# A change to a kernel

A Trainium2 kernel in raw Bass for eight cores. Each change is traced through the code before it is run; then its result is given, and at the end why.

## The inputs

From the reference program:

~~~python
D_MODEL = 1024
BATCH = 1
SEQ = 1024
DEPTH = 2
GRID_W = 64
CTX_LEN = 256
N_MIXERS = 4
ATT_HEADS = 8
ATT_DK = 64
ATT_DV = 2 * ATT_DK
ATT_QK_WIDTH = ATT_HEADS * 2 * ATT_DK
ATT_WIDTH = ATT_HEADS * ATT_DV
Q_BLOCK = 128
ROPE_BASE = 10000.0
CONF_WIDTH = D_MODEL
CONF_KW = 31
SC_WIDTH = D_MODEL
SC_KW = 3
POOL_WIDTH = D_MODEL
POOL_WINDOWS = (2, 4, 8, 16)
POOL_GROUP = POOL_WIDTH // len(POOL_WINDOWS)
DEEPNORM_ALPHA = (2 * DEPTH) ** 0.25
DEEPNORM_BETA = (8 * DEPTH) ** -0.25
LN_EPS = 1e-5
kernel_name = "hybrid_interleaved_diffusion_block"
_drawn_inputs = setup_inputs
def setup_inputs(seed: int = 0) -> dict:
    key = jax.random.key(seed)
    ks = iter(jax.random.split(key, 64))
    nrm = lambda shape, s: jax.random.normal(next(ks), shape, jnp.float32) * s
    nA, nB, nC, nD = (_layers_of_kind(k) for k in range(N_MIXERS))
    D = D_MODEL
    return {
        "x": nrm((BATCH, SEQ, D), 1.0),
        "c": nrm((BATCH, D), 1.0),
        "ctx": nrm((BATCH, CTX_LEN, D), 1.0),
        "c_ctx": nrm((D,), 1.0),
        "mod_w": nrm((DEPTH, D, 3 * D), D ** -0.5),
        "mod_b": nrm((DEPTH, 3 * D), 0.02),
        "ln_g": 1.0 + nrm((DEPTH, D), 0.05),
        "ln_b": nrm((DEPTH, D), 0.02),
        "attn_w_in": nrm((nA, D, 2 * ATT_QK_WIDTH + 2 * ATT_WIDTH), D ** -0.5),
        "attn_w_out": nrm((nA, ATT_WIDTH, D), ATT_WIDTH ** -0.5 * DEEPNORM_BETA),
        "attn_lambda_q1": nrm((nA, ATT_DK), 0.1),
        "attn_lambda_k1": nrm((nA, ATT_DK), 0.1),
        "attn_lambda_q2": nrm((nA, ATT_DK), 0.1),
        "attn_lambda_k2": nrm((nA, ATT_DK), 0.1),
        "attn_subln_g": 1.0 + nrm((nA, ATT_DV), 0.05),
        "conf_w_in": nrm((nB, D, 3 * CONF_WIDTH), D ** -0.5),
        "conf_dw_w": nrm((nB, CONF_KW, CONF_WIDTH), CONF_KW ** -0.5),
        "conf_dw_b": nrm((nB, CONF_WIDTH), 0.02),
        "conf_ln_g": 1.0 + nrm((nB, CONF_WIDTH), 0.05),
        "conf_ln_b": nrm((nB, CONF_WIDTH), 0.02),
        "conf_w_out": nrm((nB, CONF_WIDTH, D), CONF_WIDTH ** -0.5 * DEEPNORM_BETA),
        "sc_w_in": nrm((nC, D, 4 * SC_WIDTH), D ** -0.5),
        "sc_conv_w": nrm((nC, SC_KW, SC_WIDTH), SC_KW ** -0.5),
        "sc_w_out": nrm((nC, SC_WIDTH, D), SC_WIDTH ** -0.5 * DEEPNORM_BETA),
        "pool_w_in": nrm((nD, D, 2 * POOL_WIDTH), D ** -0.5),
        "pool_w_group": nrm((nD, len(POOL_WINDOWS), POOL_GROUP, POOL_GROUP), POOL_GROUP ** -0.5),
        "pool_scale": 1.0 + nrm((nD, POOL_WIDTH), 0.1),
        "pool_w_out": nrm((nD, POOL_WIDTH, D), POOL_WIDTH ** -0.5 * DEEPNORM_BETA),
    }
def setup_inputs(seed=0):
    import zlib
    import numpy as np
    out = dict(_drawn_inputs(seed))
    spreads = {}
    factors = {'mod_b': 5.643,
     'attn_lambda_q1': 200.0,
     'attn_lambda_q2': 45.952,
     'attn_lambda_k2': 23.464,
     'attn_subln_g': 8.0,
     'conf_dw_b': 8.0,
     'conf_ln_g': 8.0,
     'conf_ln_b': 29.984}
    for name, (base, spread) in spreads.items():
        noise = np.random.default_rng([zlib.crc32(name.encode()), seed]).standard_normal(out[name].shape)
        drawn = base * np.exp(spread * noise) if base else spread * noise
        out[name] = __import__('jax').numpy.asarray(drawn.astype(out[name].dtype))
    for name, factor in factors.items():
        out[name] = (out[name] * factor).astype(out[name].dtype)
    return out
~~~

## The kernel

This version passes the check below. Parts that the changes do not touch are left out, as marked.

~~~python
import math
from contextlib import ExitStack
import concourse.bass as bass
from concourse import mybir
F32 = mybir.dt.float32
F32R = mybir.dt.float32r
ALU = mybir.AluOpType
ACT = mybir.ActivationFunctionType
AX = mybir.AxisListType
CORES = 8
P = 128
D = 1024
KT = D // P
L = 1024
LC = 256
LT = L + LC
HEADS = 8
DK = 64
DV = 128
BANK = 512
KEYT = LT // P
CONF_KW = 31
PAD = (CONF_KW - 1) // 2
OWN = L // CORES
WIN = OWN + 2 * PAD
QROWS = WIN // 2
# ... lines 27 to 30 left out
RMS_SHRINK = 2.0 ** -30
MASK_HALF_SWAP = list(range(16, 32)) + list(range(16))
V_MODB, V_LNG, V_LNB, V_DWB, V_CLNG, V_CLNB, V_SUBG = 0, 48, 64, 80, 88, 96, 104
V_N = 105
PAIR = 2 * DV
VHALF = KEYT // 2
VRING = 3 * VHALF
SCORES = 4
OUT_BANKS = (0, 1, 2, 5)
T_GROUPS = [(0, 3), (3, 3), (6, 3), (9, 1)]
LATE_MOD = [(0, j) for j in range(2 * KT, 3 * KT)] + [(1, j) for j in range(3 * KT)]
MOD_PER_SLOT = 5
# ... lines 43 to 51 stand in the diff
        self.nc, self.stack, self.tag = nc, stack, tag
        self.sem_stack = stack if sems is None else sems
    def sb(self, name, shape, dt=F32):
        return self.stack.enter_context(self.nc.sbuf_tensor(f"{self.tag}_{name}", shape, dt))
# ... lines 56 to 59 left out
    def sems(self, names):
        return [self.sem(n) for n in names.split()]
class Keep:
    pass
# ... lines 64 to 75 stand in the diff
    return 1 if h == 1 else h // 2 if h % 2 == 0 and h > 2 else 0
def kv_order():
    order = [("k", 0), ("v", 0, 0), ("v", 0, 1), ("k", 1)]
    for h in range(1, HEADS):
        if values_due(h):
            order += [("v", values_due(h), 0), ("v", values_due(h), 1)]
        if h < HEADS - 1:
            order.append(("k", h + 1))
    return order
def attention(nc, io, keep, ps, sems):
    UNITS, KV = unit_order(), kv_order()
    RING = 3
    FIRST_RING = 2 * RING
# ... lines 89 to 91 left out
    with ExitStack() as stack:
        m = Memory(nc, stack, "at", sems)
# ... lines 94 to 108 left out
        turned = m.sb("turned", [P, LT])
        rope_q = m.sb("rope_q", [P, 2, WIN])
# ... lines 111 to 114 left out
        row_c = m.sb("row_c", [P, D])[:]
# ... lines 116 to 118 left out
        mean_w = m.sb("mean_w", [P, P])
        c_cols = m.sb("c_cols", [P, KT, 2])
        shift = m.sb("shift", [P, KT, 2])
        mod0 = m.sb("mod0", [P, KT, 2, 2])
        lam_in = m.sb("lam_in", [P, 4, DK])
        lam = m.sb("lam", [P, 6])
# ... lines 125 to 130 left out
        with ExitStack() as early:
            more_unit = Memory(nc, early, "st").sb("more_unit", [P, RING, D])
        prob = m.sb("prob", [P, 3, LT])
        a_t = m.sb("a_t", [P, 2, 3 * WIN])
        rope = keep.work.rearrange("p (a n) -> p a n", a=2)
        res = keep.res
        row_ctx = v[:, 0:D // PAIR, :].rearrange("p a n -> p (a n)")
# ... lines 138 to 151 stand in the diff
            "k_ready k_copied k_swapped k_sin k_cos k_roped k_hi_done k_lo_done")
        (v_ready, v_copied) = m.sems("v_ready v_copied")
        (q_ready, q_copied, q_swapped, q_mul, q_roped, q_hi_done, q_lo_done) = m.sems(
            "q_ready q_copied q_swapped q_mul q_roped q_hi_done q_lo_done")
        (s_ready, peak_done, exp_done, weighed, scaled, diff_done) = m.sems(
            "s_ready peak_done exp_done weighed scaled diff_done")
        (t_ready, t_copied_act, t_copied_dve, pv_step, sq_done, mean_ready, std_done, rms_done, normed) = m.sems(
            "t_ready t_copied_act t_copied_dve pv_step sq_done mean_ready std_done rms_done normed")
        z_ready, z_done, late_silu, early_gated, gated, last_gated = m.sems(
            "z_ready z_done late_silu early_gated gated last_gated")
        gate_done = m.sem("gate_done")
        keep.v_ready, keep.z_done, keep.gate_done = v_ready, z_done, gate_done
# ... lines 164 to 168 left out
        def first_tile(kt, which):
            n = 2 * kt + 1 - which
            slot = n % FIRST_RING
            return unit[:, slot, :] if slot < RING else more_unit[:, slot - RING, :]
        def wait_first(eng, kt, which):
# ... lines 174 to 180 stand in the diff
            return (p * KEYT + tile) % VRING
    def on_sync(sp):
        def load_first(kt, which):
            n = 2 * kt + 1 - which
            if n >= FIRST_RING:
                old = kt - FIRST_RING // 2
# ... lines 187 to 194 stand in the diff
            n = at_unit[u]
            if n < RING:
# ... lines 197 to 204 stand in the diff
                    sp.wait_ge(mod_used, old[1] + 1)
                elif old[0] == "q":
                    sp.wait_ge(q_ready, old[1] + 1)
                else:
                    sp.wait_ge(z_ready, old[1] + 1)
            src = {"mod": lambda: io["mod_t"][u[1]], "q": lambda: io["w_f"][u[1]],
                   "z": lambda: io["w_f"][HEADS + u[1]]}[u[0]]()
            sp.dma_start(unit[:, n % RING, :], src).then_inc(unit_in[n % RING], 16)
        def load_kv(u):
            n = at_kv[u]
            if n >= 2:
                sp.wait_ge(kv_lo, n - 1)
            src = io["w_k"][u[1]] if u[0] == "k" else io["w_v"][u[1], u[2]]
            sp.dma_start(kv_raw[:, n % 2, :], src).then_inc(kv_in[n % 2], 16)
        sp.dma_start(c_cols[:], io["c_cols"]).then_inc(c_in, 16)
# ... lines 220 to 246 stand in the diff
            for n in late_mods(h):
                if n == late_mods(h)[0] + 2:
                    if h == 1:
                        load_kv(("v", 1, 1))
                    if h < HEADS - 1:
# ... lines 252 to 259 stand in the diff
        for t in range(EARLY_Z, HEADS):
            load_unit(("z", t))
    def on_tensor(pe):
        def key_step(kt):
            w = slice(kt * P, (kt + 1) * P)
            for part, (wt, h) in enumerate(((wk_hi, h_hi), (wk_hi, h_lo), (wk_lo, h_hi))):
                for bank, at, n in ((3, 0, BANK), (4, BANK, BANK), (5, L, LC)):
                    last = nc.tensor.matmul(ps[:, bank, 0:n], wt[:, w], h[:, kt, at:at + n],
                                            start=(kt == 0 and part == 0), stop=(kt == KT - 1 and part == 2))
            return last
        def value_step(kt, tile, out, opens=True):
            cols = slice(kt % 4 * PAIR, (kt % 4 + 1) * PAIR)
            tok = slice(tile * P, (tile + 1) * P)
            for part, (h, w) in enumerate(((h_hi, wv_hi), (h_hi, wv_lo), (h_lo, wv_hi))):
                last = nc.tensor.matmul(out, h[:, kt, tok], w[:, kt // 4, cols],
                                        start=(kt == 0 and part == 0 and opens), stop=(kt == KT - 1 and part == 2),
                                        skip_group_check=not opens)
            return last
        def window_product(out, u, src):
            wait_unit(pe, u)
            for kt in range(KT):
                last = nc.tensor.matmul(out, unit_tile(u)[:, kt * P:(kt + 1) * P], src[:, kt, :],
                                        start=kt == 0, stop=kt == KT - 1)
            return last
        def scores(g, s, banks=(0, 1, 2), free=None):
# ... lines 285 to 295 left out
            for bank, at, n in zip(banks, (0, BANK, L), (BANK, BANK, LC)):
                for first, q in ((True, q_a), (False, q_b)):
                    last = nc.tensor.matmul(ps[0:QROWS, bank, 0:n], q[:, mp, rows], k_s[:, mp, at:at + n],
# ... lines 299 to 304 left out
        def transposes(g, tg):
            at, n = T_GROUPS[tg]
# ... lines 307 to 311 left out
            for k in range(n):
                for i in range(2):
                    last = nc.tensor.transpose(
                        ps[:, 3 + tg % 2, k * WIN + i * QROWS:k * WIN + (i + 1) * QROWS],
                        prob[0:QROWS, i, (at + k) * P:(at + k + 1) * P], ident[0:QROWS, 0:QROWS])
            last.then_inc(t_ready, 1)
        def product_v(g, tg):
            at, n = T_GROUPS[tg]
            pe.wait_ge(t_copied_act if tg % 2 == 0 else t_copied_dve, 2 * g + tg // 2 + 1)
            for k in range(n):
                key = at + k
                cols = slice(g % 2 * DV, (g % 2 + 1) * DV)
                last = nc.tensor.matmul(ps[:, 7, 0:WIN], v[:, v_slot(g // 2, key), cols],
                                        a_t[:, tg % 2, k * WIN:(k + 1) * WIN],
                                        start=key == 0, stop=key == KEYT - 1)
            last.then_inc(pv_step, 1)
        def attend(g, before=None, between=None, late=None):
            if before is not None:
                before()
            if g + 1 < HEADS:
                queries(g + 1)
            transposes(g, 0)
            transposes(g, 1)
            if between is not None:
                between()
# ... lines 337 to 343 stand in the diff
                pe.wait_ge(v_copied, 3 * (g + 1) + 1)
            product_v(g, 1)
            transposes(g, 3)
            if late is not None:
                late()
            if g % 2 == 0 and g > 0:
                pe.wait_ge(v_copied, 3 * (g + 1) + 2)
            product_v(g, 2)
            if g % 2 == 0 and g > 0:
                pe.wait_ge(v_copied, 3 * (g + 1) + 3)
            product_v(g, 3)
        def queries(h):
# ... lines 356 to 362 stand in the diff
            bank, tiles = value_bank(h, f), ((0, 1), (2, 3), (4,))[f]
# ... lines 364 to 371 stand in the diff
            else:
                pe.wait_ge(v_copied, 3 * h + (1 if f == 2 else 0))
            for n, tile in enumerate(tiles):
                for kt in range(KT):
                    last = value_step(kt, half * VHALF + tile, ps[:, bank, n * PAIR:(n + 1) * PAIR])
            last.then_inc(v_ready, 1)
        def early_z(t):
# ... lines 379 to 435 stand in the diff
                scores(g, s)
                if s == 0 and g > 0:
                    mean(g - 1)
# ... lines 439 to 445 stand in the diff
                for kt in KEY_STEPS[s]:
# ... lines 447 to 455 stand in the diff
        def late_z(t):
            bank = 6 if t % 2 == 1 else 7
            if t == EARLY_Z:
                pe.wait_ge(v_copied, 3 * HEADS)
            elif t == EARLY_Z + 1:
                pe.wait_ge(normed, g)
            else:
                pe.wait_ge(z_done, t - 1)
            window_product(ps[:, bank, 0:WIN], ("z", t), h_win).then_inc(z_ready, 1)
        scores(g, 0, LAST_BANKS[0])
        mean(g - 1)
        pe.wait_ge(q_copied, HEADS)
        pe.wait_ge(v_copied, 3 * HEADS)
# ... lines 469 to 480 left out
        pe.wait_ge(z_done, HEADS - 1)
# ... lines 482 to 488 left out
    def on_scalar(act):
# ... lines 490 to 518 left out
        def value_copy(h, f):
            act.wait_ge(v_ready, 3 * h + f + 1)
            if h > 2:
                act.wait_ge(pv_step, 4 * (h - 1))
            tile, n = ((0, 2), (2, 2), (4, 1))[f]
            to = v_slot(h // 2, h % 2 * VHALF + tile)
            bank = value_bank(h, f)
            nc.scalar.activation(v[:, to:to + n, :], ps[:, bank, 0:n * PAIR].rearrange("p (t c) -> p t c", t=n),
                                 ACT.Copy).then_inc(v_copied, 1)
        def query_copy(h):
            act.wait_ge(q_ready, h + 1)
            if h > 0:
                act.wait_ge(q_roped, h)
            nc.scalar.activation(q_raw[:], ps[:, 5, 0:WIN], ACT.Copy, scale=DK ** -0.5).then_inc(q_copied, 1)
        def query_high(h):
            act.wait_ge(q_roped, h + 1)
            if h > 0:
                act.wait_ge(s_ready, 4 * h)
            for q, to, mp in ((q_a, 0, 0), (q_a, 1, 1), (q_b, 1, 0), (q_b, 0, 1)):
                nc.scalar.activation(q[to * DK:(to + 1) * DK, mp, :], q_turned[mp * DK:(mp + 1) * DK, :],
                                     ACT.Copy).then_inc(q_hi_done, 1)
        def last_exponential(s):
# ... lines 541 to 547 left out
            nc.scalar.activation(into, ps[0:QROWS, first:first + 3, :].rearrange("p b n -> p (b n)")[:, 0:LT], ACT.Exp,
                                 bias=peak[0:QROWS, s:s + 1],
                                 accum_out=total[0:QROWS, s:s + 1]).then_inc(exp_done, 1)
# ... lines 551 to 556 left out
        def exponential(g, s):
# ... lines 558 to 563 left out
            nc.scalar.activation(prob[0:QROWS, buf, :],
                                 ps[0:QROWS, 0:3, :].rearrange("p b n -> p (b n)")[:, 0:LT], ACT.Exp,
                                 bias=peak[0:QROWS, s:s + 1],
                                 accum_out=total[0:QROWS, s:s + 1]).then_inc(exp_done, 1)
        def copy_transposed(g, tg):
            n = T_GROUPS[tg][1]
            act.wait_ge(t_ready, 4 * g + tg + 1)
            if tg >= 2:
                act.wait_ge(pv_step, 4 * g + tg - 1)
            elif g > 0:
                act.wait_ge(pv_step, 4 * g)
            nc.scalar.activation(a_t[:, tg % 2, 0:n * WIN], ps[:, 3 + tg % 2, 0:n * WIN],
                                 ACT.Copy).then_inc(t_copied_act, 1)
# ... lines 577 to 581 left out
        def root(g):
# ... lines 583 to 585 left out
            nc.scalar.activation(rms[:], ps[:, 7, WIN:2 * WIN], ACT.Sqrt, bias=eps_shrunk[:],
                                 scale=RMS_SHRINK).then_inc(std_done, 1)
        def filler(h, f):
            if h > 2:
                value_copy(h, f)
# ... lines 591 to 614 stand in the diff
            act.wait_ge(x_in[kt], 16)
            for a, cols in ((0, slice(0, L)), (1, slice(L, LT))):
                nc.scalar.activation(x_t[:, kt, cols], x_t[:, kt, cols], ACT.Identity, scale=mod0[:, kt, 1, a:a + 1],
                                     bias=mod0[:, kt, 0, a:a + 1]).then_inc(h_done, 1)
# ... lines 619 to 644 stand in the diff
                root(g - 1)
            for s in range(SCORES):
                exponential(g, s)
                if s == 0 and values_due(h):
                    for half in range(2):
                        split_high(("v", values_due(h), half))
            key_copy(h)
            if h < HEADS - 1:
                split_high(("k", h + 1))
            filler(h, 0)
# ... lines 655 to 666 stand in the diff
        root(g - 1)
        last_exponential(0)
        last_exponential(1)
# ... lines 670 to 674 left out
        copy_transposed(g, 0)
        late = (HEADS - 1 - EARLY_Z) * WIN
        act.wait_ge(z_done, HEADS - 1)
        nc.scalar.activation(z_s[:, 0:late], z_s[:, 0:late], ACT.Silu).then_inc(late_silu, 1)
        copy_transposed(g, 2)
        late_z_copy(HEADS - 1)
        act.wait_ge(z_done, HEADS)
        nc.scalar.activation(z_s[:, late:late + WIN], z_s[:, late:late + WIN], ACT.Silu).then_inc(late_silu, 1)
        squares(g)
        root(g)
    def on_gpsimd(pool):
        def split_low(u):
            n = at_kv[u]
            pool.wait_ge(kv_hi, n + 1)
            hi, lo = (wk_hi[:], wk_lo[:]) if u[0] == "k" else (wv_hi[:, u[2], :], wv_lo[:, u[2], :])
            nc.gpsimd.tensor_sub(lo, kv_raw[:, n % 2, :], hi.bitcast(F32)).then_inc(kv_lo, 1)
        def scale(g, i):
            pool.wait_ge(weighed, 4 * g + 2 * i + 2)
            nc.gpsimd.tensor_scalar(prob[0:QROWS, 1 + i, :], prob[0:QROWS, 1 + i, :],
                                    weight[0:QROWS, i:i + 1], 1.0, ALU.mult, ALU.mult).then_inc(scaled, 1)
        nc.gpsimd.memset(mean_w[:], 1.0 / DV).then_inc(set_done, 1)
        nc.gpsimd.memset(eps_shrunk[:], EPS * RMS_SHRINK).then_inc(set_done, 1)
# ... lines 697 to 708 left out
        for kt in range(KT):
# ... lines 710 to 723 left out
        for t in range(EARLY_Z, HEADS - 1):
            pool.wait_ge(normed, t + 1)
            pool.wait_ge(late_silu, 1)
            nc.gpsimd.tensor_mul(keep.og[:, t, :], keep.og[:, t, :],
                                 z_s[:, (t - EARLY_Z) * WIN:(t - EARLY_Z + 1) * WIN]).then_inc(gated, 1)
    def on_vector(dve):
        def vcol(base, kt):
            return keep.vec[:, base + kt:base + kt + 1]
        def mod_sum(n, out):
            wait_unit(dve, ("mod", n))
            if n == 0:
                dve.wait_ge(row_done, 1)
            else:
                dve.wait_ge(mod_used, n)
            nc.vector.scalar_tensor_tensor(out=straight[:], in0=unit_tile(("mod", n)), scalar=1.0, in1=row_c,
                                           op0=ALU.mult, op1=ALU.mult, accum_out=out).then_inc(mod_used, 1)
        def split_low(kt):
            dve.wait_ge(h_hi_done, kt + 1)
            nc.vector.tensor_sub(h_lo[:, kt, :], x_t[:, kt, :],
# ... lines 743 to 765 stand in the diff
            if n < len(todo):
                layer, j = LATE_MOD[todo[n]]
                out = keep.gate0[:, j - 2 * KT:j - 2 * KT + 1] if layer == 0 else keep.mod1[:, j:j + 1]
                mod_sum(todo[n], out)
        def maximum(g, s, bank=0):
            dve.wait_ge(s_ready, 4 * g + s + 1)
            nc.vector.tensor_reduce(peak[0:QROWS, s:s + 1],
                                    ps[0:QROWS, bank:bank + 3, :].rearrange("p b n -> p (b n)")[:, 0:LT], AX.X, ALU.max,
                                    negate=True).then_inc(peak_done, 1)
        def weigh(g, i):
# ... lines 776 to 779 left out
            nc.vector.tensor_mul(weight[0:QROWS, i:i + 1], inverse[0:QROWS, 2 * i + 1:2 * i + 2],
                                 lam[0:QROWS, 5:6]).then_inc(weighed, 1)
        def difference(g, i, plus=None):
            dve.wait_ge(scaled, 2 * g + i + 1)
            nc.vector.scalar_tensor_tensor(out=prob[0:QROWS, i, :], in0=prob[0:QROWS, i, :] if plus is None else plus,
                                           scalar=inverse[0:QROWS, 2 * i:2 * i + 1],
                                           in1=prob[0:QROWS, 1 + i, :], op0=ALU.mult,
                                           op1=ALU.add).then_inc(diff_done, 1)
        def key_turn(h):
            dve.wait_ge(k_copied, 2 * h + 1)
            nc.vector.stream_shuffle(turned[:, 0:L], straight[:], MASK_HALF_SWAP).then_inc(k_swapped, 1)
        def key_rope(h):
            if h == 0:
                dve.wait_ge(rope_in, 32)
            dve.wait_ge(k_swapped, h + 1)
            nc.vector.tensor_mul(turned[:, 0:L], turned[:, 0:L], rope[:, 1, :]).then_inc(k_sin, 1)
            nc.vector.tensor_mul(straight[:], straight[:], rope[:, 0, :]).then_inc(k_cos, 1)
        def key_add(h):
            dve.wait_ge(k_sin, h + 1)
            dve.wait_ge(k_cos, h + 1)
            nc.vector.tensor_add(turned[:, 0:L], turned[:, 0:L], straight[:]).then_inc(k_roped, 1)
        def key_low(h):
            for mp in range(2):
                dve.wait_ge(k_hi_done, 2 * h + mp + 1)
                rows, other = slice(mp * DK, (mp + 1) * DK), slice((1 - mp) * DK, (2 - mp) * DK)
                nc.vector.tensor_sub(k_s[other, mp, :], turned[rows, :],
                                     k_s[rows, mp, :].bitcast(F32)).then_inc(k_lo_done, 1)
        def query_rope(h):
            dve.wait_ge(q_copied, h + 1)
            if h > 0:
                dve.wait_ge(q_lo_done, 4 * h)
                dve.wait_ge(q_hi_done, 4 * h)
            nc.vector.stream_shuffle(q_turned[:], q_raw[:], MASK_HALF_SWAP).then_inc(q_swapped, 1)
            dve.wait_ge(q_swapped, h + 1)
            nc.vector.tensor_mul(q_turned[:], q_turned[:], rope_q[:, 1, :]).then_inc(q_mul, 1)
            nc.vector.tensor_mul(q_raw[:], q_raw[:], rope_q[:, 0, :]).then_inc(q_mul, 1)
            dve.wait_ge(q_mul, 2 * h + 2)
            nc.vector.tensor_add(q_turned[:], q_turned[:], q_raw[:]).then_inc(q_roped, 1)
        def query_low(h):
            dve.wait_ge(q_hi_done, 4 * h + 4)
            for mp in range(2):
                rows, other = slice(mp * DK, (mp + 1) * DK), slice((1 - mp) * DK, (2 - mp) * DK)
                for q, to in ((q_a, other), (q_b, rows)):
                    nc.vector.tensor_sub(q[to, mp, :], q_turned[rows, :],
                                         q_a[rows, mp, :].bitcast(F32)).then_inc(q_lo_done, 1)
        def copy_transposed(g, tg):
            n = T_GROUPS[tg][1]
            dve.wait_ge(t_ready, 4 * g + tg + 1)
            if tg >= 2:
                dve.wait_ge(pv_step, 4 * g + tg - 1)
            elif g > 0:
                dve.wait_ge(pv_step, 4 * g)
            nc.vector.tensor_copy(a_t[:, tg % 2, 0:n * WIN],
                                  ps[:, 3 + tg % 2, 0:n * WIN]).then_inc(t_copied_dve, 1)
        def norm(g):
            dve.wait_ge(std_done, g + 1)
            nc.vector.reciprocal(rms[:], rms[:]).then_inc(rms_done, 1)
            dve.wait_ge(rms_done, g + 1)
            if EARLY_Z <= g < 2 * EARLY_Z:
# ... lines 839 to 850 stand in the diff
                                 lam_in[:, 2 * n + 1, :]).then_inc(lam_mul, 1)
        dve.wait_ge(lam_mul, 2)
        for n in range(2):
            nc.vector.tensor_reduce(lam[:, n:n + 1], lam_in[:, 2 * n, :], AX.X, ALU.add).then_inc(lam_sum, 1)
        dve.wait_ge(lam_exp, 1)
        nc.vector.tensor_sub(lam[:, 4:5], lam[:, 3:4], lam[:, 2:3]).then_inc(lam_ready, 1)
        dve.wait_ge(lam_ready, 1)
        nc.vector.tensor_scalar_add(lam[:, 5:6], lam[:, 4:5], -LAMBDA_INIT).then_inc(lam_ready, 1)
# ... lines 859 to 870 stand in the diff
            if g > 0:
                norm(g - 1)
            if 0 < g <= EARLY_Z:
                dve.wait_ge(normed, g)
                dve.wait_ge(z_done, g)
                nc.vector.tensor_mul(keep.og[:, g - 1, :], keep.og[:, g - 1, :],
                                     keep.og[:, EARLY_Z + g - 1, :]).then_inc(early_gated, 1)
# ... lines 878 to 918 left out
def conformer(nc, io, keep, ps, sems, out):
    RING = 10
    HALF = KT // 2
# ... lines 922 to 927 left out
    U_WO, U_AG, U_Z, U_OUT = 0, KT, 3 * KT, 4 * KT
    N_UNITS = 5 * KT
    TAIL = KT - 1
# ... lines 931 to 935 left out
    UNITS = list(range(U_AG))
# ... lines 937 to 948 left out
    with ExitStack() as stack:
# ... lines 950 to 957 left out
        shift = m.sb("shift", [P, WIN])
# ... lines 959 to 963 left out
        mean_w = m.sb("mean_w", [P, P])
# ... lines 965 to 981 left out
        xw_in, const_in, out_done = m.sems("xw_in const_in out_done")
# ... lines 983 to 985 left out
        set_done, col_done, x_scaled, diag_done, tail_ready = m.sems("set_done col_done x_scaled diag_done tail_ready")
# ... lines 987 to 1007 left out
        def z_psum(t):
            at = t % HALF * OWN
# ... lines 1010 to 1014 left out
        def vcol(base, kt):
            return vec[:, base + kt:base + kt + 1]
        def tap_product(engine, t, first, taps_n):
            row = y[:, slot(t), first:first + OWN]
# ... lines 1019 to 1024 left out
    def on_sync(sp):
# ... lines 1026 to 1029 left out
        for n, u in enumerate(UNITS):
            if n >= RING:
                old = UNITS[n - RING]
# ... lines 1033 to 1041 left out
        for kt in OUT_ORDER:
# ... lines 1043 to 1142 left out
        for kt in range(HALF):
            square(kt)
        for kt in range(HALF + 1, TAIL):
# ... lines 1146 to 1166 left out
        for kt in range(KT):
# ... lines 1168 to 1197 left out
        for kt in range(HALF, KT):
# ... lines 1199 to 1205 left out
        for kt in range(KT):
# ... lines 1207 to 1254 left out
        for kt in range(KT):
# ... lines 1256 to 1264 left out
        for kt in range(HALF, KT):
# ... lines 1266 to 1269 left out
        for kt in FIN_ACT:
# ... lines 1271 to 1316 left out
        for kt in range(1, KT, 2):
# ... lines 1318 to 1325 left out
        for kt in FIN_POOL:
# ... lines 1327 to 1520 left out
        for kt in FIN_DVE:
# ... lines 1522 to 1533 left out
        ps = m.psum("ps", [P, 8, BANK])
# ... lines 1535 to 1557 left out
def rope_tables():
    import numpy as np
    half = DK // 2
# ... lines 1561 to 1566 left out
    both = np.stack([np.cos(ang).T, (np.sin(ang) * sign).T], axis=1)
    return np.ascontiguousarray(np.concatenate([both, both], axis=0).astype(np.float32))
def kernel(x, c, ctx, c_ctx, mod_w, mod_b, ln_g, ln_b,
# ... lines 1570 to 1580 left out
    vec = np.concatenate([v.reshape(-1, P) for v in columns], axis=0).T
    def pieces(w):
        n = w.shape[1] // P
        return w.reshape(KT, P, n, P).transpose(2, 1, 0, 3).reshape(n, P, D)
    w_in = a(attn_w_in)[0]
    w_v = w_in[:, 2 * D:3 * D].reshape(2, 4, P, HEADS // 2, PAIR).transpose(3, 0, 2, 1, 4).reshape(HEADS // 2, 2, P, D)
    conf = pieces(a(conf_w_in)[0]).reshape(3, KT, P, D)
    conf = np.concatenate([conf[:2].transpose(1, 0, 2, 3).reshape(2 * KT, P, D), conf[2]], axis=0)
    w_f = np.concatenate([pieces(w_in[:, 0:D]), pieces(w_in[:, 3 * D:]), pieces(a(attn_w_out)[0]), conf,
                          pieces(a(conf_w_out)[0])], axis=0)
    taps = a(conf_dw_w)[0].reshape(CONF_KW, KT, P).transpose(2, 1, 0)
    rope = rope_tables()
# ... lines 1593 to 1599 stand in the diff
        "rope": rope, "taps": taps,
    }
    shared = {k: np.ascontiguousarray(v) for k, v in shared.items()}
    in_maps = []
    for core in range(CORES):
        at = core * OWN - PAD + np.arange(WIN)
        near = np.clip(at, 0, L - 1)
        inside = ((at >= 0) & (at < L)).astype(np.float32)
        own = {
            "x_win": a(x)[0][near].T.reshape(KT, P, WIN).transpose(1, 0, 2),
            "rope_q": rope[:, :, near],
            "edge": np.broadcast_to(np.stack([inside[:PAD], inside[PAD + OWN:]])[None], (P, 2, PAD)),
# ... lines 1612 to 1614 left out
    io = {k: nc.dram_tensor(f"in_{k}", v.shape, mybir.dt.from_np(v.dtype), kind="ExternalInput").ap()
# ... lines 1616 to 1621 left out
    return np.concatenate(parts, axis=0).reshape(1, L, D)
~~~

## The check

Each version is built for the chip and then run in the instruction-level simulator with its race detector on. The run must end, and the outputs must be finite and agree with the reference within bounds. A version can fail by a data race, a semaphore race, a deadlock, NaN or inf, wrong values, a read of memory that it has not written, or a refusal by the build. The simulator fills memory that was never written with NaN and refuses most reads of bytes that still belong to an earlier tile.

## Change 1, to the kernel above

~~~diff
--- before.py
+++ after.py
@@ -43,9 +43,9 @@
 EARLY_Z = 3
 LATE_Z = HEADS - EARLY_Z
 LAST_BANKS = ((0, 1, 2), (3, 4, 5))
-FIRST_VALUES = (6, 7, 0, 1)
-Z_EARLY = (6, 7, 6)
-EARLY_COPIES = 2
+FIRST_BANKS = (6, 7, 0, 1, 2)
+STEP_TILES = 6
+Z_EARLY = (7, 5, 5)
 KEY_STEPS = [(0, 1), (2, 3), (4, 5, 6), (7,)]
 class Memory:
     def __init__(self, nc, stack, tag, sems=None):
@@ -64,12 +64,12 @@
 def late_mods(h):
     return range(min((h - 1) * MOD_PER_SLOT, len(LATE_MOD)), min(h * MOD_PER_SLOT, len(LATE_MOD)))
 def unit_order():
-    order = [("q", 0)] + [("z", t) for t in range(EARLY_Z - 1)]
+    order = [("q", 0), ("z", 0)]
     for h in range(1, HEADS):
         order += [("mod", n) for n in late_mods(h)]
         order.append(("q", h))
-        if h == 1:
-            order.append(("z", EARLY_Z - 1))
+        if h < EARLY_Z:
+            order.append(("z", h))
     order += [("z", t) for t in range(EARLY_Z, HEADS)]
     return order
 def values_due(h):
@@ -138,14 +138,16 @@
         shift_scratch = v[:, D // PAIR:2 * D // PAIR, :].rearrange("p a n -> p (a n)")
         ctx_scratch = straight[:]
         z_s = turned
-        const_in, c_in, row_in, ctx_in, lam_in_sem, rope_in, win_in = m.sems(
-            "const_in c_in row_in ctx_in lam_in rope_in win_in")
+        raw_rows = (turned[0:1, 0:D], v[0:1, 2 * D // PAIR:3 * D // PAIR, :].rearrange("p a n -> p (a n)"))
+        row_banks = ((0, 1), (6, 7))
+        const_in, c_in, row_in, row_spread, lam_in_sem, rope_in, win_in = m.sems(
+            "const_in c_in row_in row_spread lam_in rope_in win_in")
         unit_in = [m.sem(f"unit_in{n}") for n in range(RING)]
         kv_in = [m.sem(f"kv_in{n}") for n in range(2)]
         x_in = keep.ring_in[0:KT]
         first_in = unit_in + [m.sem("first_in")] + keep.ring_in[KT:]
-        (set_done, c_done, row_done, scale_sums, shift_sums, ctx_sums, mod_used, mod_ready, h_done, h_hi_done,
-         h_lo_done, win_done, kv_hi, kv_lo) = m.sems("set_done c_done row_done scale_sums shift_sums ctx_sums mod_used "
+        (set_done, c_done, row_done, scale_sums, shift_sums, mod_used, mod_ready, h_done, h_hi_done,
+         h_lo_done, win_done, kv_hi, kv_lo) = m.sems("set_done c_done row_done scale_sums shift_sums mod_used "
                                                      "mod_ready h_done h_hi_done h_lo_done win_done kv_hi kv_lo")
         (lam_mul, lam_sum, lam_exp, lam_ready) = m.sems("lam_mul lam_sum lam_exp lam_ready")
         (k_ready, k_copied, k_swapped, k_sin, k_cos, k_roped, k_hi_done, k_lo_done) = m.sems(
@@ -174,7 +176,9 @@
             n = 2 * kt + 1 - which
             eng.wait_ge(first_in[n % FIRST_RING], 16 * (n // FIRST_RING + 1))
         def scale_psum(kt):
-            return ps[:, 2, 2 * kt:2 * kt + 2]
+            return ps[:, 2 - kt % 2, 2 * kt:2 * kt + 2]
+        def shift_psum():
+            return ps[:, 2, 2 * KT:2 * KT + 2]
         def value_bank(h, f):
             return 6 if h == 2 else (6, 5, 6)[f]
         def v_slot(p, tile):
@@ -187,8 +191,7 @@
                 if which == 1:
                     sp.wait_ge(scale_sums, old + 1)
                 else:
-                    sp.wait_ge(shift_sums, old + 1)
-                    sp.wait_ge(ctx_sums, old + 1)
+                    sp.wait_ge(shift_sums, 2 * (old + 1))
             sp.dma_start(first_tile(kt, which), io["w_scale" if which == 1 else "w_shift"][kt]
                          ).then_inc(first_in[n % FIRST_RING], 16)
         def load_unit(u):
@@ -197,8 +200,7 @@
                 if n % 2 == 0:
                     sp.wait_ge(scale_sums, KT - 1 + n // 2)
                 else:
-                    sp.wait_ge(shift_sums, KT - 1)
-                    sp.wait_ge(ctx_sums, KT - 1)
+                    sp.wait_ge(shift_sums, 2 * (KT - 1))
             else:
                 old = UNITS[n - RING]
                 if old[0] == "mod":
@@ -220,27 +222,26 @@
         for kt in range(KT):
             load_first(kt, 1)
             if kt == 0:
-                for row, name, came in ((row_c, "c", row_in), (row_ctx, "c_ctx", ctx_in)):
-                    sp.dma_start(row, io[name].partition_broadcast(P).rearrange("p a n -> p (a n)")
-                                 ).then_inc(came, 16)
+                for row, name in zip(raw_rows, ("c", "c_ctx")):
+                    sp.dma_start(row, io[name]).then_inc(row_in, 16)
             load_first(kt, 0)
             if kt == 0:
                 sp.dma_start(keep.vec[:], io["vec"]).then_inc(const_in, 16)
             sp.dma_start(x_t[:, kt, :], io["x_t"][kt]).then_inc(x_in[kt], 16)
             if kt == 0:
                 load_kv(("k", 0))
+            if kt == 1:
                 load_kv(("v", 0, 0))
-            if kt == 2:
+            if kt == 3:
                 load_kv(("v", 0, 1))
+        sp.dma_start(rope[:], io["rope"]).then_inc(rope_in, 16)
         sp.dma_start(h_win[:], io["x_win"]).then_inc(win_in, 16)
+        sp.dma_start(rope_q[:], io["rope_q"]).then_inc(rope_in, 16)
+        load_unit(("q", 0))
+        load_kv(("k", 1))
         sp.dma_start(lam_in[:], io["lam"].partition_broadcast(P).rearrange("p a b n -> p (a b) n")
                      ).then_inc(lam_in_sem, 16)
-        load_kv(("k", 1))
-        sp.dma_start(rope[:], io["rope"]).then_inc(rope_in, 16)
-        sp.dma_start(rope_q[:], io["rope_q"]).then_inc(rope_in, 16)
-        load_unit(("q", 0))
-        for t in range(EARLY_Z - 1):
-            load_unit(("z", t))
+        load_unit(("z", 0))
         for h in range(1, HEADS):
             if h == 1:
                 load_kv(("v", 1, 0))
@@ -252,8 +253,8 @@
                         load_kv(("k", h + 1))
                 load_unit(("mod", n))
             load_unit(("q", h))
-            if h == 1:
-                load_unit(("z", EARLY_Z - 1))
+            if h < EARLY_Z:
+                load_unit(("z", h))
             if h < HEADS - 1 and h > 1 and values_due(h + 1):
                 for half in range(2):
                     load_kv(("v", values_due(h + 1), half))
@@ -337,7 +338,7 @@
             if g > 0:
                 pe.wait_ge(normed, g)
             else:
-                pe.wait_ge(z_done, 2)
+                pe.wait_ge(z_done, 1)
             product_v(g, 0)
             transposes(g, 2)
             if g % 2 == 0 and g > 0:
@@ -356,7 +357,6 @@
             pe.wait_ge(k_copied, 2 * h + 2)
             if h == 0:
                 pe.wait_ge(win_done, KT)
-                pe.wait_ge(v_copied, 1)
             window_product(ps[:, 5, 0:WIN], ("q", h), h_win).then_inc(q_ready, 1)
         def values(h, f):
             p, half = h // 2, h % 2
@@ -364,8 +364,6 @@
             if f == 0 and half == 0:
                 pe.wait_ge(kv_lo, at_kv[("v", p, 1)] + 1)
             if h == 2:
-                if f == 1:
-                    pe.wait_ge(z_done, EARLY_Z)
                 pe.wait_ge(v_copied, 3 * h + f)
             elif f == 1:
                 pe.wait_ge(q_copied, h + 1)
@@ -379,57 +377,71 @@
             bank = Z_EARLY[t]
             if t == 0:
                 pe.wait_ge(v_copied, 2)
-            elif t == 1:
-                pe.wait_ge(v_copied, 3)
             else:
-                pe.wait_ge(v_copied, 7)
+                pe.wait_ge(q_copied, t + 1)
             window_product(ps[:, bank, 0:WIN], ("z", t), h_win).then_inc(z_ready, 1)
+        def spread_row(n):
+            if n == 0:
+                pe.wait_ge(set_done, 1)
+                pe.wait_ge(row_in, 32)
+            for half, bank in enumerate(row_banks[n]):
+                last = nc.tensor.matmul(ps[:, bank, :], mean_w[0:1, :], raw_rows[n][:, half * BANK:(half + 1) * BANK],
+                                        start=True, stop=True)
+            last.then_inc(row_spread, 1)
         def scale(kt):
             wait_first(pe, kt, 1)
             for n in range(KT):
                 last = nc.tensor.matmul(scale_psum(kt), first_tile(kt, 1)[:, n * P:(n + 1) * P],
                                         c_cols[:, n, :], start=n == 0, stop=n == KT - 1)
             last.then_inc(scale_sums, 1)
-        def first_value(tile):
-            if tile == KEYT - 1:
-                return ps[:, 2, 0:PAIR], True
-            if tile == KEYT - 2:
-                return ps[:, 5, PAIR:2 * PAIR], False
-            at = tile % 2 * PAIR
-            return ps[:, FIRST_VALUES[tile // 2], at:at + PAIR], tile % 2 == 0
+        def shift(kt):
+            wait_first(pe, kt, 0)
+            for n in range(KT):
+                last = nc.tensor.matmul(shift_psum(), first_tile(kt, 0)[:, n * P:(n + 1) * P],
+                                        c_cols[:, n, :], start=n == 0, stop=n == KT - 1)
+            last.then_inc(shift_sums, 2)
+        def first_values(kt, tiles):
+            if kt == 0 and tiles[0] == 0:
+                pe.wait_ge(row_done, 2)
+            if kt % 4 == 0 and tiles[0] == 0:
+                pe.wait_ge(kv_lo, kt // 4 + 2)
+            for tile in tiles:
+                at = tile % 2 * PAIR
+                last = value_step(kt, tile, ps[:, FIRST_BANKS[tile // 2], at:at + PAIR], tile % 2 == 0)
+            return last
+        def rest_values(bank, tiles):
+            for n, tile in enumerate(tiles):
+                for kt in range(KT):
+                    last = value_step(kt, tile, ps[:, bank, n * PAIR:(n + 1) * PAIR])
+            return last
+        spread_row(0)
         pe.wait_ge(c_done, 1)
         scale(0)
-        pe.wait_ge(mod_ready, 1)
+        shift(0)
+        spread_row(1)
+        pe.wait_ge(row_done, 1)
         scale(1)
         for kt in range(KT):
             pe.wait_ge(h_hi_done, kt + 1)
             pe.wait_ge(h_lo_done, kt + 1)
             if kt == 0:
                 pe.wait_ge(kv_lo, 1)
-            if kt == KT - 1:
-                value_step(kt, KEYT - 2, *first_value(KEYT - 2))
             last = key_step(kt)
             if kt == KT - 1:
                 last.then_inc(k_ready, 1)
-            if kt % 4 == 0:
-                pe.wait_ge(kv_lo, kt // 4 + 2)
-            for tile in range(KEYT - 2 if kt == KT - 1 else KEYT - 1):
-                out, opens = first_value(tile)
-                last = value_step(kt, tile, out, opens)
-            if kt == KT - 1:
-                last.then_inc(v_ready, 5)
+            if kt > 0:
+                first_values(kt, range(0, STEP_TILES // 2))
             if kt + 2 < KT:
-                pe.wait_ge(mod_ready, 2 * (kt + 2) - 1)
+                pe.wait_ge(mod_ready, 2 * (kt + 1))
                 scale(kt + 2)
+            last = first_values(kt, range(0 if kt == 0 else STEP_TILES // 2, STEP_TILES))
+        last.then_inc(v_ready, 3)
         pe.wait_ge(mod_ready, 2 * KT)
-        out, opens = first_value(KEYT - 1)
-        for kt in range(KT):
-            last = value_step(kt, KEYT - 1, out, opens)
-        last.then_inc(v_ready, 1)
+        rest_values(1, (6, 7)).then_inc(v_ready, 1)
         pe.wait_ge(set_done, 4)
         queries(0)
+        rest_values(2, (8, 9)).then_inc(v_ready, 2)
         early_z(0)
-        early_z(1)
         for h in range(1, HEADS):
             g = h - 1
             for s in range(SCORES):
@@ -439,7 +451,10 @@
                 if s == 0:
                     pe.wait_ge(kv_lo, at_kv[("k", h)] + 1)
                     pe.wait_ge(q_copied, h)
-                    pe.wait_ge(v_copied, 3 * g + 2 if g > 2 else 6)
+                    if h <= EARLY_Z:
+                        pe.wait_ge(z_done, h)
+                    else:
+                        pe.wait_ge(v_copied, 3 * g + 2)
                     if g > 0:
                         pe.wait_ge(t_copied_act, 2 * g)
                         pe.wait_ge(t_copied_dve, 2 * g)
@@ -447,9 +462,9 @@
                     last = key_step(kt)
             last.then_inc(k_ready, 1)
             if h == 1:
-                attend(g, lambda: values(2, 0), lambda: early_z(2))
+                attend(g, lambda: values(2, 0), lambda: early_z(1))
             elif h == 2:
-                attend(g, lambda: values(2, 1), lambda: values(2, 2))
+                attend(g, lambda: values(2, 1), lambda: values(2, 2), lambda: early_z(2))
             else:
                 attend(g, lambda: values(h, 0), lambda: values(h, 1), lambda: values(h, 2))
         g = HEADS - 1
@@ -591,24 +606,27 @@
             elif (h, f) == (1, 0):
                 value_copy(2, 0)
             elif (h, f) == (1, 1):
-                early_gate(2)
-            elif f < 2 and h == 2:
-                value_copy(2, f + 1)
+                early_gate(1)
+            elif h == 2:
+                if f < 2:
+                    value_copy(2, f + 1)
+                else:
+                    early_gate(2)
         def early_gate(t):
             act.wait_ge(z_ready, t + 1)
             nc.scalar.activation(keep.og[:, EARLY_Z + t, :], ps[:, Z_EARLY[t], 0:WIN], ACT.Silu).then_inc(z_done, 1)
         def first_copy(n):
-            tile, count, out = ((8, 1, ps[:, 5, PAIR:2 * PAIR]), (0, 2, ps[:, 6, :]), (2, 2, ps[:, 7, :]),
-                                (4, 2, ps[:, 0, :]), (6, 2, ps[:, 1, :]), (9, 1, ps[:, 2, 0:PAIR]))[n]
-            if n == 5:
-                act.wait_ge(v_ready, 6)
-            nc.scalar.activation(v[:, tile:tile + count, :], out.rearrange("p (t c) -> p t c", t=count),
-                                 ACT.Copy).then_inc(v_copied, 1)
+            act.wait_ge(v_ready, max(3, n + 1) if n < 4 else 6)
+            nc.scalar.activation(v[:, 2 * n:2 * n + 2, :], ps[:, FIRST_BANKS[n], :].rearrange("p (t c) -> p t c", t=2),
+                                 ACT.Copy).then_inc(v_copied, 1 if n < 4 else 2)
+        def row_silu(n):
+            act.wait_ge(row_spread, n + 1)
+            bank = row_banks[n][0]
+            nc.scalar.activation((row_c, row_ctx)[n], ps[:, bank:bank + 2, :].rearrange("p b n -> p (b n)"), ACT.Silu,
+                                 scale=float(DV)).then_inc(row_done, 1)
         act.wait_ge(c_in, 16)
         nc.scalar.activation(c_cols[:], c_cols[:], ACT.Silu).then_inc(c_done, 1)
-        for row, came in ((row_c, row_in), (row_ctx, ctx_in)):
-            act.wait_ge(came, 16)
-            nc.scalar.activation(row, row, ACT.Silu).then_inc(row_done, 1)
+        row_silu(0)
         split_high(("k", 0))
         for kt in range(KT):
             act.wait_ge(mod_ready, 2 * kt + 2)
@@ -619,26 +637,23 @@
             act.wait_ge(h_done, 2 * kt + 2)
             nc.scalar.activation(h_hi[:, kt, :], x_t[:, kt, :], ACT.Copy).then_inc(h_hi_done, 1)
             if kt == 0:
+                row_silu(1)
                 split_high(("v", 0, 0))
             if kt == 3:
                 split_high(("v", 0, 1))
-        act.wait_ge(lam_sum, 2)
-        nc.scalar.activation(lam[:, 2:4], lam[:, 0:2], ACT.Exp).then_inc(lam_exp, 1)
         key_copy(0)
         split_high(("k", 1))
-        act.wait_ge(v_ready, 5)
-        act.wait_ge(shift_sums, KT)
         first_copy(0)
         first_copy(1)
         first_copy(2)
-        query_copy(0)
         key_high(0)
         first_copy(3)
+        query_copy(0)
+        query_high(0)
         first_copy(4)
-        first_copy(5)
-        query_high(0)
         early_gate(0)
-        early_gate(1)
+        act.wait_ge(lam_sum, 2)
+        nc.scalar.activation(lam[:, 2:4], lam[:, 0:2], ACT.Exp).then_inc(lam_exp, 1)
         for h in range(1, HEADS):
             g = h - 1
             if g > 0:
@@ -655,12 +670,9 @@
             query_copy(h)
             copy_transposed(g, 0)
             key_high(h)
-            if h <= EARLY_COPIES:
-                copy_transposed(g, 2)
             query_high(h)
             filler(h, 1)
-            if h > EARLY_COPIES:
-                copy_transposed(g, 2)
+            copy_transposed(g, 2)
             filler(h, 2)
             squares(g)
         g = HEADS - 1
@@ -743,23 +755,22 @@
                                  h_hi[:, kt, :].bitcast(F32)).then_inc(h_lo_done, 1)
         def first_sums(kt):
             wait_first(dve, kt, 0)
-            for n, (row, scratch, sums) in enumerate(((row_c, shift_scratch, shift_sums),
-                                                      (row_ctx, ctx_scratch, ctx_sums))):
-                if kt == 0:
+            for n, (row, scratch) in enumerate(((row_c, shift_scratch), (row_ctx, ctx_scratch))):
+                if kt == 1:
                     dve.wait_ge(row_done, n + 1)
                 else:
-                    dve.wait_ge(sums, kt)
+                    dve.wait_ge(shift_sums, 2 * kt + n - 1)
                 nc.vector.scalar_tensor_tensor(out=scratch, in0=first_tile(kt, 0), scalar=1.0, in1=row, op0=ALU.mult,
-                                               op1=ALU.mult, accum_out=shift[:, kt, n:n + 1]).then_inc(sums, 1)
+                                               op1=ALU.mult, accum_out=shift[:, kt, n:n + 1]).then_inc(shift_sums, 1)
         def first_mods(kt):
             dve.wait_ge(scale_sums, kt + 1)
             if kt == 0:
+                dve.wait_ge(shift_sums, 2)
                 dve.wait_ge(const_in, 16)
             nc.vector.tensor_scalar(mod0[:, kt, 1, :], scale_psum(kt), vcol(V_MODB + KT, kt), 1.0, ALU.add,
                                     ALU.add).then_inc(mod_ready, 1)
-            dve.wait_ge(shift_sums, kt + 1)
-            dve.wait_ge(ctx_sums, kt + 1)
-            nc.vector.tensor_scalar(mod0[:, kt, 0, :], shift[:, kt, :], vcol(V_MODB, kt), 0.0, ALU.add,
+            dve.wait_ge(shift_sums, 2 * (kt + 1))
+            nc.vector.tensor_scalar(mod0[:, kt, 0, :], shift_psum() if kt == 0 else shift[:, kt, :], vcol(V_MODB, kt), 0.0, ALU.add,
                                     ALU.add).then_inc(mod_ready, 1)
         def late(h, n):
             todo = late_mods(h)
@@ -839,12 +850,20 @@
                 dve.wait_ge(early_gated, g - EARLY_Z + 1)
             nc.vector.scalar_tensor_tensor(out=keep.og[:, g, :], in0=ps[:, 7, 0:WIN], scalar=subln[:],
                                            in1=rms[:], op0=ALU.mult, op1=ALU.mult).then_inc(normed, 1)
-        for kt in range(KT):
+        first_mods(0)
+        split_low(0)
+        for kt in range(1, KT):
             first_sums(kt)
-            if kt > 0:
+            if kt > 1:
                 split_low(kt - 1)
             first_mods(kt)
         split_low(KT - 1)
+        key_turn(0)
+        key_rope(0)
+        key_add(0)
+        key_low(0)
+        query_rope(0)
+        query_low(0)
         dve.wait_ge(lam_in_sem, 16)
         for n in range(2):
             nc.vector.tensor_mul(lam_in[:, 2 * n, :], lam_in[:, 2 * n, :],
@@ -859,12 +878,6 @@
         nc.vector.tensor_scalar_mul(subln[:], keep.vec[:, V_SUBG:V_SUBG + 1],
                                     (1.0 - LAMBDA_INIT) * RMS_SHRINK ** 0.5).then_inc(lam_ready, 1)
         dve.wait_ge(lam_ready, 3)
-        key_turn(0)
-        key_rope(0)
-        key_add(0)
-        query_rope(0)
-        key_low(0)
-        query_low(0)
         for h in range(1, HEADS):
             g = h - 1
             maximum(g, 0)
@@ -1593,7 +1606,8 @@
     shared = {
         "x_t": tokens.T.reshape(KT, P, LT), "vec": vec, "c": a(c).reshape(1, D), "c_ctx": a(c_ctx).reshape(1, D),
         "c_cols": np.stack([a(c).reshape(KT, P).T, a(c_ctx).reshape(KT, P).T], axis=-1),
-        "w_shift": a(mod_w)[0][:, 0:D].T.reshape(KT, P, D), "w_scale": pieces(a(mod_w)[0][:, D:2 * D]),
+        "w_shift": np.concatenate([pieces(a(mod_w)[0][:, 0:P]), a(mod_w)[0][:, P:D].T.reshape(KT - 1, P, D)]),
+        "w_scale": pieces(a(mod_w)[0][:, D:2 * D]),
         "mod_t": np.concatenate([a(mod_w)[0][:, 2 * D:], a(mod_w)[1]], axis=1).T.reshape(len(LATE_MOD), P, D),
         "w_k": pieces(w_in[:, D:2 * D]), "w_v": w_v, "w_f": w_f,
         "lam": np.stack([a(v)[0] for v in (attn_lambda_q1, attn_lambda_k1, attn_lambda_q2, attn_lambda_k2)])[None],
~~~

### Trace

1. The hunks, in order.
   - Constants: `FIRST_BANKS = (6, 7, 0, 1, 2)`, `STEP_TILES = 6`, `Z_EARLY = (7, 5, 5)`. The unit order becomes q0, z0, m0-4, q1, z1, m5-9, q2, z2.
   - `raw_rows` are one-partition views of `turned` and of `v` slots 8-11. `row_banks` are (0,1) and (6,7). `row_spread` replaces `ctx_in`, and `ctx_sums` folds into `shift_sums`.
   - `scale_psum` alternates banks 2 and 1; `shift_psum` is bank 2, columns 16-17.
   - Sync: new waits and load order. Tensor: row spreading, a matmul for shift 0, split first values, `rest_values`, moved early z.
   - Scalar: `first_copy` and `row_silu`, with the copies reordered around the queries. Vector: `first_sums` starts at 1, and lam moves after query 0. Host: `w_shift` piece 0 is re-laid.

2. Row spreading. `mean_w[0:1,:]` (1/128) times a [1,512] row gives [128,512], one full bank, and `scale=float(DV)` undoes 1/128. The Trainium skill limits a matmul output to one bank, which this fills exactly. `set_done` ≥ 1 follows the first Pool memset, which writes `mean_w`; `row_in` ≥ 32 needs both DMAs. The old code loaded `row_ctx`, a view of `v`, from the same DRAM row on the same queue, so a DMA into a view of `v` is no new kind of operand.

3. Is bank 1 free for `scale(1)`? `row_silu(0)` reads banks 0-1, and `pe.wait_ge(row_done, 1)` stands before `scale(1)`. Banks 6, 7 and 0 are first used for values after `row_done` ≥ 2. Both orders are direct.

4. Scale and shift in bank 2. `first_mods(0)` waits for `scale_sums` 1 and `shift_sums` 2 before reading. `scale(2)` waits for `mod_ready` ≥ 2; `scale(7)` at kt=5 waits for 12, so `first_mods(5)` has left bank 1. The start of `shift(0)` clears bits, not the finished scale 0 data.

5. Can `shift_sums` be met by the wrong engine? PE adds 2; DVE's first +1 comes only after its own wait for 2. At kt=2 the waits are 3 and 4, exactly the kt=1 sums. Sync's kt=3 load waits for 2, and z0 in slot 1 (last tile kt=6) waits for 14. The counts agree.

6. First values. At kt=0, tile 0 opens bank 6 and tile 1 then overwrites clear bits without start; banks 7 and 0 repeat this. The halves cover tiles 0-2 and 3-5 at kt=1..7. At kt=4, `kv_lo` ≥ 3. `v_ready` goes 3, 4, 6; the copies wait for 3, 3, 3, 4, 6 and bring `v_copied` to 6.

7. Does `first_copy(0)` overwrite `row_ctx` too soon? The removed ACT wait on `shift_sums` is replaced by a chain: `first_mods(7)` waits for 16, `split_low(7)` follows, PE waits for `h_lo_done` 8, then raises `v_ready`. Scratch in `v` slots 4-7 and `straight` is covered alike.

8. Host layout. Piece 0 has the same [k, kt, m] order as `w_scale`, which `shift(0)` contracts with `c_cols`. The other seven rows stay transposed for `first_sums`. Values hold.

9. Early z. z0 in bank 7 waits for `v_copied` 2, which covers copy 1; `product_v(0)` waits for `z_done` 1. z1 and z2 in bank 5 wait for `q_copied` 2 and 3, and the next keys in bank 5 wait for `z_done` 2 and 3. `values(2, 1)` loses its z wait because bank 6 no longer holds z2.

10. Deadlock? z1 is unit 8 and waits on m3 (`mod_used` 4), what z2 did before. z2 is unit 15 and waits on m8 (`mod_used` 9); `early_z(2)` is late in `attend(1)`, and the printed DVE steps of that head do not depend on it. The exact `late` call positions are left out. ACT reaches `early_gate(2)` after `copy_transposed(1, 2)`, so `product_v(2)` is not held. At start-up lam follows `query_low(0)`, while `early_gate(0)` needs only z0. No cycle appears.

11. Banks 0-2 at the first scores. `scores(0, 0)` writes banks 0, 1 and 2. Which reads must be over? `first_copy(2)`, `(3)` and `(4)`, from banks 0, 1 and 2. Before, all six copies stood ahead of `query_high(0)` on ACT, so a wait on the finished query (`q_hi_done`, then DVE's `q_lo_done`) also covered the bank 2 copy. Now the order is `query_copy(0)`, `query_high(0)`, `first_copy(4)`. The query chain ends ahead of the bank 2 copy.

12. Does another printed wait close it? PE after `rest_values(2, (8, 9))` runs `early_z(0)`, which waits for `v_copied` 2 and for its unit, then enters h=1, s=0: `scores(g, s)` comes first. The `z_done` ≥ 1 wait, reached on ACT after `first_copy(4)`, stands behind that call, as did the removed `v_copied` ≥ 6. So `z_done` orders later keys and values, not this write.

13. The matmul into bank 2 and ACT's read of tiles 8-9 touch the same bank and quadrants, partitions 0-78. The Trainium skill says the hardware does not arbitrate such a pair but raises a collision, and that separate engines order only through semaphores. The opening waits of `scores` are left out; a `v_copied` wait there would close this, but none is printed. In the old order the query chain alone sufficed, so no such line was needed.

14. Weighing. Counters, accumulation bits, layout and unit order hold. The one open access is the write of bank 2 by `scores(0, 0)` against the read by `first_copy(4)`: on the printed lines nothing orders them. The forecast is a data race on PSUM bank 2, with the reservation that an unseen wait inside `scores` may close it.

Verdict before the run: it fails with a data race (chance of passing: 42 in 100).

### Result

The version passed the check. It also gave the right result on a Trainium2 chip.

## Why change 1 passed

A near version failed with a data race:

~~~text
PsumBankConflict: PSUM bank conflict (core 0): DVE READ(keep_ps) and the earlier PE WRITE(keep_ps) both use PSUM bank 2, partitions 0-31, and nothing orders them: the earlier instruction is PE instruction #18 and engine DVE is only synchronized with PE instructions through #10.
Prior Instruction I-335 :  PE Matmult out=[dt.float32@keep_ps_set+1040:[[4096, 128], [1, 2]]] in=[dt.float32@at_c_cols_set+14:[[16, 128], [1, 2]], dt.float32@at_unit_set+1920:[[3072, 128], [1, 128]]] start_tensor_calc=False stop_tensor_calc=True tile_size=(128, 128) tile_position=(0, 0)  update:S[at_shift_sums]+=2
[cut]
~~~

From that version to this one:

~~~diff
--- before.py
+++ after.py
@@ -766,4 +766,5 @@
             dve.wait_ge(scale_sums, kt + 1)
             if kt == 0:
+                dve.wait_ge(shift_sums, 2)
                 dve.wait_ge(const_in, 16)
             nc.vector.tensor_scalar(mod0[:, kt, 1, :], scale_psum(kt), vcol(V_MODB + KT, kt), 1.0, ALU.add,
@@ -1606,5 +1607,6 @@
         "x_t": tokens.T.reshape(KT, P, LT), "vec": vec, "c": a(c).reshape(1, D), "c_ctx": a(c_ctx).reshape(1, D),
         "c_cols": np.stack([a(c).reshape(KT, P).T, a(c_ctx).reshape(KT, P).T], axis=-1),
-        "w_shift": a(mod_w)[0][:, 0:D].T.reshape(KT, P, D), "w_scale": pieces(a(mod_w)[0][:, D:2 * D]),
+        "w_shift": np.concatenate([pieces(a(mod_w)[0][:, 0:P]), a(mod_w)[0][:, P:D].T.reshape(KT - 1, P, D)]),
+        "w_scale": pieces(a(mod_w)[0][:, D:2 * D]),
         "mod_t": np.concatenate([a(mod_w)[0][:, 2 * D:], a(mod_w)[1]], axis=1).T.reshape(len(LATE_MOD), P, D),
         "w_k": pieces(w_in[:, D:2 * D]), "w_v": w_v, "w_f": w_f,
~~~

The easiest place to break is bank 2 at the start. `scale_psum(0)` is bank 2, columns 0-1, and `shift_psum()` is bank 2, columns 16-17. PE runs `scale(0)` and then `shift(0)`, so DVE may see `scale_sums` at 1 while the shift matmuls still write that bank. Disjoint columns do not help: by the PSUM skill page, two engines must be kept apart by bank and quadrant.

In `first_mods(0)` the line `dve.wait_ge(shift_sums, 2)` now stands before the first read. The near version had only the later `shift_sums` wait, ahead of the second read. Its message fits exactly. Offset 1040 is 2·512 + 16, the shift output; input offset 1920 is slot 1 with n = 7; the update is `at_shift_sums` += 2. Two spreading matmuls, eight of scale and eight of shift make #10 the last scale matmul, all that DVE was synchronized with, and #18 the last shift matmul.

After that, `mod_ready` 2 holds `scale(2)` off bank 2, and odd scales use bank 1. The same kernel also gave the right result on the chip. The second hunk, on `w_shift`, has no part in this conflict: it gives piece 0 the layout that `shift(0)` contracts with `c_cols`, so by the code the near version with only the wait added would still have computed wrong shift values. A chip run of the near version: not run.

The trace in hindsight. Step 4 named the deciding wait and closed it rightly, though without saying that the columns differ and the bank alone makes the conflict. The wrong steps are 13 and 14. Step 13 argued "In the old order the query chain alone sufficed, so no such line was needed". That shows only that a wait was not necessary, not that it is absent. The facts in steps 11 and 12 are right: `first_copy(4)` follows `query_high(0)`, and no printed wait before `scores(g, s)` covers it. But the opening of `scores` is not printed, so these lines prove neither order nor race. Step 14 nevertheless ranked it as the finding, with a reservation. The pass means the access is ordered in the version that ran; likely by a wait in the unprinted opening of `scores`, which no message confirms. The printed code would have supported only "undecided here". The counts in steps 5, 9 and 10 recount correctly.

To carry over. When a change puts a second PE result into a PSUM bank and quadrant that another engine already reads, check that each of the reader's accesses is ordered after that PE write, or the PE write after the access, even where the columns are disjoint.
